# A change to a kernel

A Trainium2 kernel in Tile. Each change is traced through the code before it is run; then its result is given, and at the end why.

## The inputs

From the reference program:

~~~python
D_MODEL = 1024
BATCH = 1
SEQ = 256
DEPTH = 2
GRID_W = 64
MEM_LEN = 256
HEAD_DIM = 64
Q_BLOCK = 128
ROPE_THETA = 10000.0
LN_EPS = 1e-5
RMS_EPS = 1e-6
NA_HEADS = 4
NA_ROWS = 8
NA_COLS = 16
GQA_HEADS = 8
GQA_KV_HEADS = 2
GQA_GROUP = GQA_HEADS // GQA_KV_HEADS
MLA_HEADS = 4
MLA_Q_RANK = 256
MLA_KV_RANK = 128
MLA_NOPE = 64
MLA_ROPE = 32
MLA_V = 64
N_BRANCH = 3
A_WIDTH = NA_HEADS * HEAD_DIM
B_WIDTH = GQA_HEADS * HEAD_DIM
C_WIDTH = MLA_HEADS * MLA_V
IN_SPLITS = (A_WIDTH, A_WIDTH, A_WIDTH,
             B_WIDTH, GQA_KV_HEADS * HEAD_DIM, GQA_KV_HEADS * HEAD_DIM,
             MLA_Q_RANK, MLA_KV_RANK, MLA_ROPE,
             N_BRANCH * D_MODEL)
IN_COLS = sum(IN_SPLITS)
MEM_HEADS = 4
MEM_HEAD_DIM = D_MODEL // MEM_HEADS
D_FF = ((8 * D_MODEL // 3 + 127) // 128) * 128
N_EXPERTS = 8
TOP_K = 2
N_DENSE = (DEPTH + 1) // 2
N_MOE = DEPTH // 2
ALPHA = (2 * DEPTH) ** 0.25
BETA = (8 * DEPTH) ** -0.25
ROT_DIM = HEAD_DIM // 4
ROPE_THETA_2 = 500000.0
def setup_inputs(seed=0):
    out = dict(first_inputs(seed))
    for name, value in second_inputs(seed + 1).items():
        if name != "x":
            out[name + "_2"] = value
    return out
def setup_inputs(seed=0):
    import zlib
    import numpy as np
    out = dict(_drawn_inputs(seed))
    spreads = {}
    factors = {'na_rpb': 2.678,
     'gqa_q_norm': 7.368,
     'gqa_k_norm': 7.962,
     'mla_q_norm': 4.23,
     'mla_kv_norm': 3.431,
     'qk_norm_g_2': 3.703,
     'diff_subln_g_2': 4.268}
    for name, (base, spread) in spreads.items():
        noise = np.random.default_rng([zlib.crc32(name.encode()), seed]).standard_normal(out[name].shape)
        drawn = base * np.exp(spread * noise) if base else spread * noise
        out[name] = jnp.asarray(drawn.astype(out[name].dtype))
    for name, factor in factors.items():
        out[name] = (out[name] * factor).astype(out[name].dtype)
    return out
~~~

## The kernel

This version passes the check below. Parts that the changes do not touch are left out, as marked.

~~~python
import math
from contextlib import ExitStack, nullcontext
import numpy as np
import concourse.bass as bass
import concourse.tile as tile
from concourse import mybir
from concourse.masks import make_identity
from concourse._compat import with_exitstack
F32 = mybir.dt.float32
F32R = mybir.dt.float32r
BF16 = mybir.dt.bfloat16
I32 = mybir.dt.int32
AF = mybir.ActivationFunctionType
ALU = mybir.AluOpType
AX = mybir.AxisListType
PSUM = bass.MemoryType.PSUM
P = 128
D = 1024
S = 256
KC = D // P
DEPTH = 2
DFF = 2816
FC = DFF // P
NEXP = 8
ALPHA = (2 * DEPTH) ** 0.25
LN_EPS = 1e-5
RMS_EPS = 1e-6
NEG = -1.0e30
GONE = -3.0e38
SLOTS = 128
RAW_BUFS = 8
SPLIT_BUFS = 8
TAIL = 8
AHEAD = 4
LEAD = 30
LEAD_1 = 30
LEAD_2 = 30
T_FROM = 512
NEXT_SPLIT = 8
NEXT_RAW = 8
FF_CHUNKS = [(i, min(i + 512, DFF)) for i in range(0, DFF, 512)]
TWO_PI_PARTS_BITS = 12
def _split_const(value, bits, parts):
    out = []
    rest = value
    for _ in range(parts):
        m, e = math.frexp(rest)
        part = math.ldexp(round(math.ldexp(m, bits)), e - bits)
        out.append(part)
        rest -= part
    return out
class _Net:
    def __init__(self, ctx, tc, d, out):
        self.tc, self.nc, self.d, self.out = tc, tc.nc, d, out
        pool = lambda n, b, **k: ctx.enter_context(tc.tile_pool(name=n, bufs=b, **k))
        self.wp = pool("wp", SPLIT_BUFS)
        self.tp = pool("tp", 2)
        self.cp = pool("cp", 1)
        self.gp = pool("gp", 2)
        self.pp = pool("pp", 5)
        self.qp = pool("qp", 3)
        self.sp = pool("sp", 32)
        self.bp = pool("bp", 2)
# ... lines 64 to 67 left out
        self.early = []
        self.chain, self.ahead, self.lead, self.upto = [], 0, LEAD, AHEAD
        c, nc = self.cp, self.nc
        self.h = c.tile([P, 2, D], F32, name="h")
        self.ident = c.tile([P, P], F32, name="ident")
        make_identity(nc, self.ident)
    def const(self, name, shape, src):
        t = self.cp.tile([P] + list(shape), F32, name=name)
        self.nc.sync.dma_start(t, src)
        return t
    def load_consts(self):
        d, c, nc = self.d, self.cp, self.nc
        self.rope_c = self.const("rope_c", [2, 64], d["c_rope_c"].rearrange("(t p) c -> p t c", p=P))
        self.namask = self.const("namask", [64], d["c_namask"])
        self.cmask = c.tile([P, 3 * P], F32, name="cmask")
        self.causal = self.cmask[:, :P]
        nc.sync.dma_start(self.causal, d["c_causal"])
        nc.sync.dma_start(self.cmask[:, 2 * P:], d["c_causal"])
        nc.vector.memset(self.cmask[:, P:2 * P], 0.0)
        self.row = self.const("row", [8 + SLOTS], d["c_row"][0].partition_broadcast(P))
    def small(self, n=16, dt=F32):
        return self.sp.tile([P, 16], dt, tag="sm", name="sm")[:, :n]
    def ptile(self):
        return self.pp.tile([P, 640], F32, tag="p", name="p")
    def qtile(self):
        return self.qp.tile([P, 512], F32, tag="q", name="q")
    def mm(self):
        return self.pmm.tile([P, 512], F32, tag="mm", name="mm")
    def ps_s(self):
        return self.psS.tile([P, 2, 512], F32, tag="S", name="pS")
    def ps_t(self):
        return self.psT.tile([P, 512], F32, tag="T", name="pT")
    def new_x(self):
        T = self.tp.tile([P, 2, KC, S], F32R, tag="T", name="T")
        return T[:, 0], T[:, 1], T
    def big(self, dt=F32):
        return (self.cp.tile([P, 6144], dt, tag="G", name="G"), self.cp.tile([P, 5632], dt, tag="Z", name="Z"))
    def copy(self, out, in_):
        self.flip ^= 1
        if self.flip:
            return self.nc.scalar.copy(out, in_)
        return self.nc.vector.tensor_copy(out, in_)
    def unit(self, *pieces):
        n = sum(p.shape[2] for p in pieces)
        cuts = [sum(q.shape[2] for q in pieces[:i]) for i in range(len(pieces))]
        return self.split_unit(pieces[0].shape[1], n,
                               [(slice(None), slice(o, o + p.shape[2]), p) for o, p in zip(cuts, pieces)])
    def unit_rows(self, pieces):
        a = sum(p.shape[1] for p in pieces)
        cuts = [sum(q.shape[1] for q in pieces[:i]) for i in range(len(pieces))]
        return self.split_unit(a, pieces[0].shape[2],
                               [(slice(o, o + p.shape[1]), slice(None), p) for o, p in zip(cuts, pieces)])
    def split_unit(self, a, n, pieces):
        if self.early:
            shape, raw, parts = self.early.pop(0)
            assert shape == (a, n)
            return parts or self.split_raw(a, n, raw)
        return self.split_raw(a, n, self.load_raw(a, n, pieces))
    def load_raw(self, a, n, pieces):
        raw = self.wp.tile([P, a, n], F32, tag="raw", name="raw", bufs=RAW_BUFS)
        for rows, cols, src in pieces:
            self.nc.sync.dma_start(raw[:, rows, cols], src)
        return raw
    def split_raw(self, a, n, raw, low=None):
        nc = self.nc
        hi = self.wp.tile([P, a, n], F32R, tag="hi", name="hi")
        lo = self.wp.tile([P, a, n], F32R, tag="lo", name="lo")
        with self.tc.high_priority(offset=self.lead) if self.lead else nullcontext():
            nc.scalar.copy(hi, raw)
            if low:
                low.tensor_sub(lo, raw, hi.bitcast(F32))
            else:
                with self.behind_chain():
                    nc.vector.tensor_sub(lo, raw, hi.bitcast(F32))
        return hi, lo
    def behind_chain(self):
        if not self.chain:
            return nullcontext()
        self.ahead += 1
        return self.tc.issue_after(self.chain[0 if self.ahead <= self.upto else -1][1])
    def mm3(self, ps, a, b, first, last):
        mm = self.nc.tensor.matmul
        mm(ps, a[0], b[0], start=first, stop=False)
        mm(ps, a[0], b[1], start=False, stop=False)
        mm(ps, a[1], b[0], start=False, stop=last)
    def proj(self, X, W, pieces, evac, toks=2):
        self.projs(X, [(W, pieces, evac)], toks)
    def projs(self, X, jobs, toks=2):
        work = []
        self.upto = AHEAD * len(jobs)
        for W, pieces, evac in jobs:
            n = sum(b - a for a, b in pieces)
            per = 2 if n > 256 else 4
            work.append((n, per, evac, [
                self.unit(*[W[k * P:(k + per) * P, a:b].rearrange("(k p) n -> p k n", p=P) for a, b in pieces])
# ... lines 163 to 174 left out
        def step(t):
            if t == 0:
                units.extend(self.unit(W[k * P:(k + 2) * P, c0:c0 + 512].rearrange("(k p) n -> p k n", p=P))
                             for k in range(0, KC, 2))
            ps = self.mm()
            for k in range(KC):
                u = units[k // 2]
                self.mm3(ps, (X[0][:, k, t * P:(t + 1) * P], X[1][:, k, t * P:(t + 1) * P]),
                         (u[0][:, k % 2], u[1][:, k % 2]), k == 0, k == KC - 1)
            evac(t, ps)
        return [lambda: step(0), lambda: step(1)]
    def gate_steps(self, X, W, c0, gates):
        def on(j):
            return lambda t, ps: self.nc.scalar.activation(gates[:, t, 512 * j:512 * j + 512], ps, AF.Tanh, scale=0.5)
        return [f for j in range(6) for f in self.proj_steps(X, W, c0 + 512 * j, on(j))]
    def proj_t(self, X, W, c0, evac):
        us = [self.unit(W[k * P:(k + 4) * P, c0:c0 + 256].rearrange("(k p) n -> p k n", p=P)) for k in (0, 4)]
        ps = self.mm().rearrange("p (j s) -> p j s", j=2)
        for j in range(2):
            for k in range(KC):
                u, kk = us[k // 4], k % 4
                self.mm3(ps[:, j], (u[0][:, kk, j * P:(j + 1) * P], u[1][:, kk, j * P:(j + 1) * P]),
                         (X[0][:, k], X[1][:, k]), k == 0, k == KC - 1)
        evac(ps)
# ... lines 199 to 212 left out
    def proj_acc(self, lhs, W, kc, fin):
        tail = min(TAIL, kc)
        self.chain, self.ahead = [], 0
        both = self.ps_s()
        acc = [[both[:, 0], both[:, 1]], [self.mm(), self.mm()]]
        def step(u, k, t):
            a = lhs(k, t)
            for half in range(2):
                cs = slice(half * 512, (half + 1) * 512)
                self.mm3(acc[t][half], a, (u[0][:, 0, cs], u[1][:, 0, cs]), k == 0, k == kc - 1)
        def get(k):
            return self.unit(W[k * P:(k + 1) * P].rearrange("(k p) n -> p k n", p=P))
# ... lines 225 to 229 left out
        for t in range(2):
            for j, u in enumerate(us):
                step(u, kc - tail + j, t)
            fin(t, acc[t])
    def split_out(self, ps, hi, lo, scale=None):
        nc = self.nc
        if scale is None:
            a = nc.scalar.copy(hi, ps)
            b = nc.vector.tensor_sub(lo, ps, hi.bitcast(F32))
        else:
            a = nc.scalar.activation(hi, ps, AF.Copy, scale=scale)
            b = nc.vector.scalar_tensor_tensor(lo, ps, scale, hi.bitcast(F32), ALU.mult, ALU.subtract)
        return a.ins, b.ins
    def transpose_split(self, srcs, hi, lo, scale=None):
        ps = self.ps_t()
        n = len(srcs)
        for j, s in enumerate(srcs):
            self.nc.tensor.transpose(ps[:, j * P:(j + 1) * P], s, self.ident)
        return self.split_out(ps[:, :n * P].rearrange("p (n s) -> p n s", n=n), hi, lo, scale)
    def to_x(self, src, t, X, scale=None):
        for g in range(2):
            sl = (slice(None), slice(4 * g, 4 * g + 4), slice(t * P, (t + 1) * P))
            last = self.transpose_split([src[:, (4 * g + j) * P:(4 * g + j + 1) * P] for j in range(4)],
                                        X[0][sl], X[1][sl], scale)
        return last
# ... lines 255 to 260 left out
        for _ in range(3):
# ... lines 262 to 268 left out
    def bcast_row(self, src):
        t = self.gp.tile([P, D], F32, tag="gb", name="gb")
        self.nc.sync.dma_start(t, src.partition_broadcast(P))
        return t
    def layer_norm(self, halves, dst, g, b, sums, mid=None):
        nc = self.nc
        mid = mid or [dst[:, :512], dst[:, 512:]]
# ... lines 276 to 290 left out
        def fin(t, acc):
            x = self.h[:, t]
            parts, sums = [], self.small(2)
            for i in range(2):
                s = slice(i * 512, (i + 1) * 512)
                parts.append(self.ptile()[:, :512])
                nc.vector.scalar_tensor_tensor(parts[i], x[:, s], ALPHA, acc[i], ALU.mult, ALU.add,
                                               accum_out=sums[:, i:i + 1])
            self.layer_norm(parts, x, g, b, sums)
            self.chain.append(self.to_x(x, t, X))
# ... lines 301 to 317 left out
    def add_and_rms(self, factor, g, X):
        nc = self.nc
        def fin(t, acc):
            x = self.h[:, t]
            for i in range(2):
                s = slice(i * 512, (i + 1) * 512)
                nc.vector.scalar_tensor_tensor(x[:, s], acc[i], factor, x[:, s], ALU.mult, ALU.add)
                if g is None:
                    nc.sync.dma_start(self.out[0, t * P:(t + 1) * P, s], x[:, s])
            if g is not None:
                self.rms_to_x(t, g, X)
        return fin
    def softmax_head(self, src, dst, off, mask=None):
# ... lines 331 to 344 left out
    def causal_mask(self, off):
        return lambda t: self.cmask[:, off[t]:off[t + 1]]
    def scores(self, heads, off, causal):
        both = self.ps_s()
        scs = [both[:, j] for j in range(2)]
        for t in range(2):
            nk = P * (t + 1) if causal else S
            for sc, (q, k, v) in zip(scs, heads):
                r = sc[:, off[t]:off[t] + nk]
                rr = r.rearrange("p (a b) -> p a b", a=2) if len(k.shape) == 3 else r
                self.nc.tensor.matmul(rr, q(t), k[:, :nk] if causal else k, start=True, stop=True)
        return scs
    def divide(self, dst, rc, off):
        for t in range(2):
            s = slice(off[t], off[t + 1])
            self.nc.gpsimd.tensor_scalar(dst[:, s], dst[:, s], rc[:, t:t + 1], 1.0, ALU.mult, ALU.mult)
    def probs_t(self, prob, causal):
        nc = self.nc
        ps = self.ps_t()
# ... lines 364 to 374 left out
    def together(self, first, ready):
        self.tc.add_manual_dep(first, ready.name, mybir.DependencyInfo(mybir.DependencyClass.Sync,
                                                                       mybir.DependencyReason.DATA),
                               reason="neighbours on the array")
# ... lines 379 to 392 left out
    def interleave(self, starts, fillers):
        done, finish = 0, None
        for i, s in enumerate(starts):
            nxt = s()
            upto = (i + 1) * len(fillers) // len(starts)
            for f in fillers[done:upto]:
                f()
            done = upto
            if finish:
                finish()
            finish = nxt
        finish()
    def attend_pair(self, heads, Y, chunks, causal, mask=None, flipped=False):
        nc = self.nc
        off = [0, P, P + S] if causal else [0, S, 2 * S]
# ... lines 408 to 434 left out
    def mixer1(self, l, X):
        nc, d = self.nc, self.d
        W = d["w_in"][l]
        G, Z = self.big()
# ... lines 439 to 443 left out
        qC = self.gp.tile([P, 4, S], F32, tag="gb", name="qC")
        kC = self.gp.tile([P, 4, S], F32, tag="gb", name="kC")
        gates = G.rearrange("p (t c) -> p t c", t=2)
        Y = self.new_x()
        gain = self.bp.tile([P, 640], F32, tag="gain", name="gain", bufs=1)
        tab = self.bp.tile([P, 2, 2, 128], F32, tag="tab", name="tab", bufs=1)
# ... lines 450 to 462 left out
        def zchunks(*cuts):
            self.projs(X, [(W, [(a, b)], lambda t, ps, a=a, b=b: self.copy(z[:, t, a - 512:b - 512], ps))
                           for a, b in cuts])
# ... lines 466 to 488 left out
            def on_qk(ps, i=i):
                dst = qkA[:, 2 * i:2 * i + 2]
                if i == 0:
                    dst, ps = (a.rearrange("p j (r c) -> p j r c", c=64) for a in (dst, ps))
                    dst = dst[:, :, :, ::-1]
                nc.scalar.activation(dst, ps, AF.Copy, scale=1.0 if i else 0.125)
# ... lines 495 to 497 left out
        for t in range(2):
# ... lines 499 to 517 left out
            kpe = self.sp.tile([P, 1, 32], F32, tag="kpe", name="kpe", bufs=2)
# ... lines 519 to 550 left out
        def toks(ap):
            return lambda t: ap[:, t * P:(t + 1) * P]
        def pair_a(c):
            heads = []
            for j in range(2):
                b = slice(64 * j, 64 * j + 64)
                vo = 64 * (2 * c + j)
                heads.append((toks(qkA[b, c]), qkA[b, 2 + c], lambda kc, vo=vo: z[:, kc, vo:vo + 64]))
            return self.attend_pair(heads, Y, [(c, 0), (c, 1)], False,
                                    mask=lambda j, t: self.na_bias(l, 2 * c + j, t), flipped=True)
        def pair_b(c):
            heads = []
            pair = ((0, 5), (4, 1), (2, 7), (6, 3))[c]
            for h in pair:
                kv = slice(64 * (h // 4), 64 * (h // 4) + 64)
                vo = 896 + 64 * (h // 4)
                heads.append((toks(qB[kv, h % 4]), kB[kv], lambda kc, vo=vo: z[:, kc, vo:vo + 64]))
            return self.attend_pair(heads, Y, [(2 + h // 2, h % 2) for h in pair], False)
        def pair_c(c):
            return self.attend_pair([(toks(qC[:96, h]), kC[:96, h], lambda kc, h=h: vC[:, kc, 64 * h:64 * h + 64])
                                     for h in (2 * c, 2 * c + 1)], Y, [(6 + c, 0), (6 + c, 1)], False)
# ... lines 572 to 575 left out
    def rope_swap(self, dst, src, cc, sn, nh, half):
        nc = self.nc
        tmp = self.sp.tile([P, 4, 32], F32, tag="rp", name="rp", bufs=4)[:, :nh]
        tm2 = self.sp.tile([P, 4, 32], F32, tag="rp", name="rp", bufs=4)[:, :nh]
        n = 2 * half
        nc.vector.tensor_mul(tmp[:, :, 0:half], src[:, :, half:n], sn[:, None, 0:half].to_broadcast([P, nh, half]))
        nc.vector.tensor_mul(tmp[:, :, half:n], src[:, :, 0:half], sn[:, None, half:n].to_broadcast([P, nh, half]))
        nc.vector.tensor_mul(tm2, src, cc[:, None].to_broadcast([P, nh, n]))
        nc.vector.tensor_add(dst, tm2, tmp)
    def heads96_t(self, stg, dst, scale):
        nc = self.nc
        ps = self.ps_t()
        for h in range(4):
            nc.tensor.transpose(ps[:96, h * P:(h + 1) * P], stg[:, h * 96:(h + 1) * 96], self.ident)
        v = ps[:96].rearrange("p (h s) -> p h s", h=4)
        if scale is None:
            nc.vector.tensor_copy(dst[:96], v)
        else:
            nc.scalar.activation(dst[:96], v, AF.Copy, scale=scale)
    def na_bias(self, l, h, t):
        nc = self.nc
        rp = self.d["na_rpb"]
        b = self.bp.tile([P, 4, 64], F32, tag="bias", name="bias")
        base = (l * 4 + h) * 15 * 127
        for r2 in range(2):
            r = 2 * t + r2
            src = bass.AP(rp.tensor, base + (7 - r) * 127, [[1, 64], [127, 4], [1, 64]])
            nc.sync.dma_start(b[r2 * 64:(r2 + 1) * 64], src)
        nc.vector.tensor_add(b, b, self.namask[:, None].to_broadcast([P, 4, 64]))
        return b.rearrange("p a b -> p (a b)")
    def merge(self, Y, branches, gates):
        nc = self.nc
        self.lead = LEAD
        M = self.new_x()
# ... lines 610 to 632 left out
    def lhs_of(self, X):
        return lambda k, t: (X[0][:, k, t * P:(t + 1) * P], X[1][:, k, t * P:(t + 1) * P])
    def out_proj(self, X, W, fin):
        self.proj_acc(self.lhs_of(X), W, KC, fin)
    def mem_prep(self):
        G = self.cp.tile([P, 6144], F32R, tag="G", name="G")
        M = tuple(G[:, o:o + 2048].rearrange("p (k s) -> p k s", k=KC) for o in (0, 2048))
        for t in range(2):
            for g in range(2):
                raw = self.ptile()[:, :512]
                self.nc.sync.dma_start(raw, self.d["mem"][0, t * P:(t + 1) * P, g * 512:(g + 1) * 512])
                sl = (slice(None), slice(4 * g, 4 * g + 4), slice(t * P, (t + 1) * P))
                self.transpose_split([raw[:, j * P:(j + 1) * P] for j in range(4)], M[0][sl], M[1][sl])
        return M
    def mem_kv(self, l, M):
        d = self.d
        Z = self.cp.tile([P, 5632], F32, tag="Z", name="Z")
        self.kM = Z[:, 0:2048].rearrange("p (k s) -> p k s", k=KC)
        self.vM = Z[:, 2048:4096].rearrange("p (t c) -> p t c", t=2)
        W = d["mem_wkv"][l]
        for u in range(4):
            self.proj_t(M, W, 256 * u, lambda ps, u=u: self.copy(self.kM[:, 2 * u:2 * u + 2], ps))
        for u in range(2):
            self.proj(M, W, [(1024 + 512 * u, 1536 + 512 * u)],
                      lambda t, ps, u=u: self.copy(self.vM[:, t, 512 * u:512 * u + 512], ps))
    def mem_attn(self, l, X):
        nc, d = self.nc, self.d
        Y = self.new_x()
        off = [0, S, 2 * S]
        qs = [self.gp.tile([P, 4, S], F32, tag="gb", name="qM") for _ in range(2)]
# ... lines 663 to 666 left out
        for h in range(4):
            qM = qs[h // 2][:, 2 * (h % 2):2 * (h % 2) + 2]
            sc = self.mm()
            for t in range(2):
                for c in range(2):
                    nc.tensor.matmul(sc[:, t * S:(t + 1) * S], qM[:, c, t * P:(t + 1) * P],
                                     self.kM[:, 2 * h + c], start=c == 0, stop=c == 1)
            prob = self.ptile()[:, :512]
            rc = self.softmax_head(sc, prob, off)
            self.divide(prob, rc, off)
            pt, _ = self.probs_t(prob, False)
            yps = self.ps_t().rearrange("p (c s) -> p c s", c=2)
            for c in range(2):
                co = h * 256 + c * P
                self.pv([yps[:, c]], [pt], [lambda kc, co=co: self.vM[:, kc, co:co + P]], False)
            self.split_out(yps, Y[0][:, 2 * h:2 * h + 2], Y[1][:, 2 * h:2 * h + 2])
        return Y
    def swiglu_act(self, pa, pg, th, s):
        nc = self.nc
        nc.vector.scalar_tensor_tensor(th, th, 1.0, pa, ALU.add, ALU.mult)
        nc.vector.scalar_tensor_tensor(s, th, 0.5, pg, ALU.mult, ALU.mult)
    def ffn(self, X, wa, wg, wd, fin):
        nc = self.nc
        hi, lo = (a[:, :FC * S].rearrange("p (k s) -> p k s", k=FC) for a in self.big(F32R))
        keep = {}
        def on_a(t, ps):
            th = self.ptile()[:, :512]
            nc.scalar.activation(th, ps, AF.Tanh, scale=0.5)
            keep[t] = (ps, th)
        for c0 in range(0, T_FROM, 512):
            def on_g(t, ps, c0=c0):
                pa, th = keep[t]
                s = self.ptile()[:, :512]
                self.swiglu_act(pa, ps, th, s)
                sl = (slice(None), slice(c0 // P, c0 // P + 4), slice(t * P, (t + 1) * P))
                self.transpose_split([s[:, j * P:(j + 1) * P] for j in range(4)], hi[sl], lo[sl])
            cols = [(c0, c0 + 512)]
            self.projs(X, [(wa, cols, on_a), (wg, cols, on_g)])
        for c0 in range(T_FROM, DFF, 256):
            pa, pg, th = (self.ptile()[:, :2 * S].rearrange("p (j s) -> p j s", j=2) for _ in range(3))
            ks = slice(c0 // P, c0 // P + 2)
            self.proj_f(X, wa, c0, pa)
            nc.scalar.activation(th, pa, AF.Tanh, scale=0.5)
            self.proj_f(X, wg, c0, pg)
            self.swiglu_act(pa, pg, th, pg)
            self.split_out(pg, hi[:, ks], lo[:, ks])
        self.proj_acc(self.lhs_of((hi, lo)), wd, FC, fin)
    def route_prep(self):
        nc, d = self.nc, self.d
        area = self.bp.tile([P, 512], F32, tag="tab", name="routing", bufs=1)
        rt = area[:, 64:128].rearrange("p (k e) -> p k e", k=KC)
        nc.sync.dma_start(rt, d["moe_router"][0].rearrange("(k p) e -> p k e", p=P))
        nc.sync.dma_start(area[:, 128:256], d["c_tri"])
        trib = self.sp.tile([P, 2, P], BF16, tag="rp", name="trib", bufs=4)
        nc.vector.tensor_copy(trib[:, 0], area[:, 128:256])
        nc.vector.memset(trib[:, 1], 1.0)
        rw = self.sp.tile([P, KC, 2, NEXP], F32R, tag="rp", name="rw", bufs=4)
# ... lines 724 to 726 left out
    def route(self, X, prep):
        nc = self.nc
        area, trib, rw = prep
        sel, gate, pos = (area[:, o:o + 16].rearrange("p (t e) -> p t e", t=2) for o in (0, 16, 32))
        selb = self.sp.tile([P, 2, NEXP], BF16, tag="rp", name="selb", bufs=4)
        for t in range(2):
            tok = slice(t * P, (t + 1) * P)
            ps = self.mm()[:, :2 * NEXP]
            for k in range(KC):
                nc.tensor.matmul(ps, X[0][:, k, tok], rw[:, k].rearrange("p a e -> p (a e)"), start=k == 0, stop=False)
            for k in range(KC):
                nc.tensor.matmul(ps[:, :NEXP], X[1][:, k, tok], rw[:, k, 0], start=False, stop=k == KC - 1)
            lg, m8, two, work, nm, ex, sm, rc = (self.small(8) for _ in range(8))
            nc.vector.memset(two, -3.2e38)
# ... lines 741 to 745 left out
            with self.tc.issue_after(self.chain[1][1]):
# ... lines 747 to 750 left out
                nc.vector.reciprocal(rc[:, 0:1], sm[:, 0:1])
                nc.vector.tensor_scalar(gate[:, t], ex, rc[:, 0:1], None, ALU.mult)
        ps = self.mm()
        mm = nc.tensor.matmul
        mm(ps[:, 0:8], trib[:, 0], selb[:, 0], start=True, stop=True)
        mm(ps[:, 8:16], trib[:, 0], selb[:, 1], start=True, stop=False)
        mm(ps[:, 8:16], trib[:, 1], selb[:, 0], start=False, stop=True)
        mm(ps[:, 16:24], trib[:, 1], selb[:, 0], start=True, stop=False)
        mm(ps[:, 16:24], trib[:, 1], selb[:, 1], start=False, stop=True)
        nc.vector.tensor_copy(pos, ps[:, 0:16].rearrange("p (t e) -> p t e", t=2))
        most = self.small(1)
        mosti = self.sp.tile([P, 1], I32, tag="mosti", name="mosti", bufs=1)
        nc.vector.tensor_reduce(most, ps[:, 16:24], AX.X, ALU.max)
        self.chain.append((None, nc.vector.tensor_copy(mosti, most).ins))
        return sel, gate, pos, mosti
    def moe(self, X, prep, rows):
        nc = self.nc
        self.tc.mark_branch_hint_location("over", "LikelyTaken", [e.engine for e in (
            nc.tensor, nc.vector, nc.scalar, nc.gpsimd, nc.sync)])
        route = self.route(X, prep)
        hs = [a.rearrange("p k s -> p (k s)").rearrange("p (t c) -> p t c", t=2) for a in self.new_x()[:2]]
        over = nc.values_load(route[3][0:1, 0:1], min_val=0, max_val=S)
        for t in range(2):
            with self.tc.issue_after(self.chain[t][0]):
                nc.scalar.copy(hs[0][:, t], self.h[:, t])
            nc.gpsimd.tensor_sub(hs[1][:, t], self.h[:, t], hs[0][:, t].bitcast(F32))
        state = route[:3] + (hs, self.big(F32R))
        place = self.marks(0, state)
        early, first_tile, second = [], self.chain[0], self.chain[1][0]
        for i in range(NEXT_RAW + NEXT_SPLIT):
            c, k = divmod(i, 4)
            c0 = (c % 2) * DFF + 512 * (c // 2)
            src = self.d["moe_w_gu"][0, 0][2 * k * P:2 * (k + 1) * P, c0:c0 + 512].rearrange("(k p) n -> p k n", p=P)
            raw = self.load_raw(2, 512, [(slice(None), slice(None), src)])
            parts = None
            if i < NEXT_SPLIT:
                self.chain = [first_tile]
                with self.tc.issue_after(second) if i > 4 else nullcontext():
                    parts = self.split_raw(2, 512, raw, nc.gpsimd if i % 2 or i > 2 else None)
            early.append(((2, 512), raw, parts))
        for t in range(2):
            nc.gpsimd.tensor_scalar(self.h[:, t], self.h[:, t], ALPHA, 1.0, ALU.mult, ALU.mult)
        with self.tc.If(over > SLOTS, label="over"):
            rest = self.small(16).rearrange("p (t e) -> p t e", t=2)
            nc.vector.tensor_scalar(rest, state[2], -float(SLOTS), None, ALU.add)
            both = self.qp.tile([P, 2, 2, P], F32R, tag="q", name="both")
            rows_x = [a[:, :, :P] for a in self.new_x()[:2]]
            for e in range(NEXP):
                self.overflow(e, state, rest, both[:, 0], both[:, 1], rows_x)
        self.early = early
        self.chain = []
        first = self.gather(0, state, place)
        pair = [first]
        for e in range(NEXP):
            xg, back = pair[-1]
            more = (lambda: pair.append(self.gather(e + 1, state))) if e % 2 and e + 1 < NEXP else None
            sl = slice(e % 2 * P, (e % 2 + 1) * P)
            self.expert(e, (xg[0][:, :, sl], xg[1][:, :, sl]), back[:, e % 2], state[1], state[4], more,
                        rows if e + 1 == NEXP else None)
    def mark(self, dst, t, e, sel, pos):
        return self.nc.vector.tensor_scalar(dst, self.row[:, 8:], pos[:, t, e:e + 1],
                                            sel[:, t, e:e + 1], ALU.is_equal, ALU.mult)
    def marks(self, e0, state):
        place = self.qp.tile([P, 2, 2, P], F32R, tag="q", name="place")
        for t in range(2):
            for j in range(2):
                self.mark(place[:, t, j], t, e0 + j, state[0], state[2])
        return place
    def gather(self, e0, state, place=None):
        nc = self.nc
        hs = state[3]
        mm = nc.tensor.matmul
        first = place is not None
        if not first:
            place = self.marks(e0, state)
        back = self.qp.tile([P, 2, 2, P], F32R, tag="q", name="back")
        ps = self.ps_t().rearrange("p (e t s) -> p e t s", e=2, t=2)
        for t in range(2):
            for j in range(2):
                nc.tensor.transpose(ps[:, j, t], place[:, t, j].bitcast(F32), self.ident)
        nc.scalar.copy(back, ps)
        xg = self.new_x()
        for g in range(4):
            ps = (self.mm if first and g % 2 else self.ps_t)().rearrange("p (k s) -> p k s", k=2)
            for j in range(2):
                k = 2 * g + j
                for t in range(2):
                    for part in range(2):
                        mm(ps[:, j], hs[part][:, t, k * P:(k + 1) * P], place[:, t].rearrange("p e s -> p (e s)"),
                           start=t == 0 and part == 0, stop=t == 1 and part == 1)
            self.gathered = self.split_out(ps, xg[0][:, 2 * g:2 * g + 2], xg[1][:, 2 * g:2 * g + 2])[0]
        return xg, back
    def expert(self, e, X, back, gate, mids, more, rows):
        nc, d = self.nc, self.d
        o = e % 2 * FC * P
        hi, lo = (a[:, o:o + FC * P].rearrange("p (k s) -> p k s", k=FC) for a in mids)
        wgu = d["moe_w_gu"][0, e]
        wd = d["moe_w_down"][0, e]
        for c0, c1 in FF_CHUNKS:
            n = c1 - c0
            keep = []
            def on_a(t, ps):
                th = self.ptile()[:, :n]
                nc.scalar.activation(th, ps, AF.Tanh, scale=0.5)
                keep.append((ps, th))
            def on_g(t, ps):
                pa, th = keep[0]
                s = self.ptile()[:, :n]
                self.swiglu_act(pa, ps, th, s)
                self.transpose_split([s[:, j * P:(j + 1) * P] for j in range(n // P)],
                                     hi[:, c0 // P:c1 // P], lo[:, c0 // P:c1 // P])
            self.proj(X, wgu, [(c0, c1)], on_a, toks=1)
            self.proj(X, wgu, [(DFF + c0, DFF + c1)], on_g, toks=1)
        if more:
            more()
        y = self.y_tiles()
        for hf in range(2):
            cs = slice(hf * 512, (hf + 1) * 512)
            ps = self.mm()
            for k in range(0, FC, 2):
                u = self.unit(wd[k * P:(k + 2) * P, cs].rearrange("(k p) n -> p k n", p=P))
                for j in range(2):
                    self.mm3(ps, (hi[:, k + j], lo[:, k + j]), (u[0][:, j], u[1][:, j]), k + j == 0, k + j == FC - 1)
            if rows and hf:
                rows = rows()
            sums = self.scatter(e, hf, ps, y, back, gate, hf and rows, sums if hf else None)
    def y_tiles(self):
        return [self.gp.tile([P, D], F32R, tag="gb", name="y") for _ in range(2)]
    def scatter(self, e, hf, yps, y, back, gate, norm=None, sums=None):
        nc = self.nc
        cs = slice(hf * 512, (hf + 1) * 512)
        self.split_out(yps, y[0][:, cs], y[1][:, cs])
        sums = sums or [self.small(2) for _ in range(2)]
        for t in range(2):
            ps = self.ps_t()
            nc.tensor.matmul(ps, back[:, t], y[0][:, cs], start=True, stop=False)
            nc.tensor.matmul(ps, back[:, t], y[1][:, cs], start=False, stop=True)
            x = self.h[:, t, cs]
            nc.vector.scalar_tensor_tensor(x, ps, gate[:, t, e:e + 1], x, ALU.mult, ALU.add,
                                           accum_out=sums[t][:, hf:hf + 1])
        if norm:
            for t in range(2):
                norm(t, sums[t])
        return sums
    def overflow(self, e, state, rest, place, back, X):
        nc, d = self.nc, self.d
        hs, mids = state[3], state[4]
        mm = nc.tensor.matmul
        for t in range(2):
            self.mark(place[:, t], t, e, state[0], rest)
        hi, lo = (a[:, :FC * P].rearrange("p (k s) -> p k s", k=FC) for a in mids)
        xh, xl = X
        for g in range(2):
            ps = self.ps_t().rearrange("p (k s) -> p k s", k=4)
            for j in range(4):
                k = 4 * g + j
                for t in range(2):
                    for part in range(2):
                        mm(ps[:, j], hs[part][:, t, k * P:(k + 1) * P], place[:, t],
                           start=t == 0 and part == 0, stop=t == 1 and part == 1)
            self.split_out(ps, xh[:, 4 * g:4 * g + 4], xl[:, 4 * g:4 * g + 4])
        ps = self.ps_t()
        for t in range(2):
            nc.tensor.transpose(ps[:, t * P:(t + 1) * P], place[:, t].bitcast(F32), self.ident)
        nc.scalar.copy(back, ps[:, :S].rearrange("p (t s) -> p t s", t=2))
        def weights(src):
            n = src.shape[1]
            raw = self.ptile()[:, :n]
            wh, wl = (self.pp.tile([P, 640], F32R, tag="p", name="w")[:, :n] for _ in range(2))
            nc.sync.dma_start(raw, src)
            nc.scalar.copy(wh, raw)
            nc.vector.tensor_sub(wl, raw, wh.bitcast(F32))
            return wh, wl
        wgu, wd = d["moe_w_gu"][0, e], d["moe_w_down"][0, e]
        for c0, c1 in FF_CHUNKS:
            n = c1 - c0
            pa, pg = self.mm()[:, :n], self.mm()[:, :n]
            for ps, o in ((pa, 0), (pg, DFF)):
                for k in range(KC):
                    self.mm3(ps, (xh[:, k], xl[:, k]), weights(wgu[k * P:(k + 1) * P, o + c0:o + c1]),
                             k == 0, k == KC - 1)
            th, s = (self.gp.tile([P, D], F32, tag="gb", name="act")[:, :n] for _ in range(2))
            nc.scalar.activation(th, pa, AF.Tanh, scale=0.5)
            self.swiglu_act(pa, pg, th, s)
            self.transpose_split([s[:, j * P:(j + 1) * P] for j in range(n // P)],
                                 hi[:, c0 // P:c1 // P], lo[:, c0 // P:c1 // P])
        yps = self.ps_s()
        yps = [yps[:, 0], yps[:, 1]]
        for k in range(FC):
            for hf in range(2):
                cs = slice(hf * 512, (hf + 1) * 512)
                self.mm3(yps[hf], (hi[:, k], lo[:, k]), weights(wd[k * P:(k + 1) * P, cs]), k == 0, k == FC - 1)
        y = self.y_tiles()
        for hf in range(2):
            self.scatter(e, hf, yps[hf], y, back, state[1])
    def rope_tables2(self):
        nc, d = self.nc, self.d
        posi = self.bp.tile([P, 2], I32, tag="posi", name="posi", bufs=1)
        posf = self.bp.tile([P, 2, 1], F32, tag="posf", name="posf", bufs=1)
        nc.sync.dma_start(posi, d["positions_2"][0].rearrange("(t p) -> p t", p=P))
        nc.vector.tensor_copy(posf.rearrange("p t o -> p (t o)"), posi)
        self.cs2 = self.cp.tile([P, 2, 2, 8], F32, name="cs2")
        r = self.small(16).rearrange("p (t c) -> p t c", t=2)
        k = self.small(16).rearrange("p (t c) -> p t c", t=2)
        nc.vector.tensor_mul(r, posf.to_broadcast([P, 2, 8]), self.row[:, None, 0:8].to_broadcast([P, 2, 8]))
        two_pi = 2.0 * math.pi
        magic = 1.5 * 2.0 ** 23
        for period in (two_pi * 512.0, two_pi):
            nc.vector.tensor_scalar(k, r, 1.0 / period, None, ALU.mult)
            nc.vector.tensor_scalar(k, k, magic, None, ALU.add)
            nc.vector.tensor_scalar(k, k, magic, None, ALU.subtract)
            for part in _split_const(period, TWO_PI_PARTS_BITS, 4):
                nc.vector.scalar_tensor_tensor(r, k, -part, r, ALU.mult, ALU.add)
        lim = 3.1415925
        nc.vector.tensor_scalar(r, r, lim, -lim, ALU.min, ALU.max)
        nc.scalar.activation(self.cs2[:, :, 1], r, AF.Sin)
        nc.vector.scalar_tensor_tensor(k, r, -1.0, r, ALU.mult, ALU.max)
        nc.vector.tensor_scalar(k, k, -1.0, math.pi / 2.0, ALU.mult, ALU.add)
        nc.scalar.activation(self.cs2[:, :, 0], k, AF.Sin)
    def rms_heads(self, x, nh, gains):
        nc = self.nc
        n = nh * 64
        sq = self.ptile()[:, :n]
        ss, v = self.small(nh), self.small(nh)
        nc.scalar.activation(sq.rearrange("p (h c) -> p h c", h=nh), x, AF.Square)
        nc.vector.tensor_reduce(ss, sq.rearrange("p (h c) -> p h c", h=nh), AX.X, ALU.add)
        nc.vector.tensor_scalar(v, ss, 1.0 / 64.0, RMS_EPS, ALU.mult, ALU.add)
        r = self.rsqrt(v, nh)
        nc.vector.tensor_mul(x, x, r[:, :, None].to_broadcast([P, nh, 64]))
        for h0, k, g in gains:
            nc.vector.tensor_mul(x[:, h0:h0 + k], x[:, h0:h0 + k], g[:, None].to_broadcast([P, k, 64]))
    def rope2(self, x, nh, t):
        nc = self.nc
        ta = self.sp.tile([P, 8, 2, 8], F32, tag="rp", name="r2", bufs=4)[:, :nh]
        tb = self.sp.tile([P, 8, 2, 8], F32, tag="rp", name="r2", bufs=4)[:, :nh]
# ... lines 986 to 994 left out
    def heads_t(self, stg, dst, nq):
        nc = self.nc
        ps = self.ps_t()
        for j in range(4):
            nc.tensor.transpose(ps[:, j * P:(j + 1) * P], stg[:, j * P:(j + 1) * P], self.ident)
        v = ps.rearrange("p (j s) -> p j s", j=4)
        if nq:
            nc.scalar.activation(dst[:, :nq], v[:, :nq], AF.Copy, scale=0.125)
        if nq < 4:
            self.copy(dst[:, nq:], v[:, nq:])
    def mixer2(self, l, X):
        nc, d = self.nc, self.d
        W = d["w_in_2"][l]
        G, Z = self.big()
# ... lines 1009 to 1017 left out
        qC = self.gp.tile([P, 4, S], F32, tag="gb", name="qC")
        kC = self.gp.tile([P, 4, S], F32, tag="gb", name="kC")
        Y = self.new_x()
        lam_init = 0.8 - 0.6 * math.exp(-0.3 * l)
        gain = self.bp.tile([P, 640], F32, tag="gain", name="gain", bufs=1)
        nc.sync.dma_start(gain[:, 0:384], d["qk_norm_g_2"][l].rearrange("a b -> (a b)").partition_broadcast(P))
        nc.sync.dma_start(gain[:, 384:512], d["diff_subln_g_2"][l].partition_broadcast(P))
        gq = [gain[:, 64 * i:64 * i + 64] for i in range(6)]
        sub = gain[:, 384:512]
        nc.vector.tensor_scalar(sub, sub, 1.0 - lam_init, None, ALU.mult)
        lp = self.bp.tile([P, 256], F32, tag="tab", name="lp", bufs=1)
        nc.sync.dma_start(lp, d["lambda_params_2"][l].rearrange("a b -> (a b)").partition_broadcast(P))
        lpv = lp.rearrange("p (a b c) -> p a b c", a=2, b=2)
        prod = gain[:, 512:640].rearrange("p (a c) -> p a c", a=2)
        nc.vector.tensor_mul(prod, lpv[:, :, 0], lpv[:, :, 1])
        ls, le, nlam = self.small(2), self.small(2), self.sp.tile([P, 1], F32, tag="nlam", name="nlam", bufs=1)
# ... lines 1034 to 1036 left out
        wis = [self.sp.tile([P, 8], F32, tag="wi", name="wi", bufs=2) for _ in range(2)]
        def on_a(t, ps):
            stg = self.ptile()
            sv = stg[:, :512].rearrange("p (h c) -> p h c", h=8)
            nc.scalar.copy(stg[:, :320], ps[:, :320])
            nc.scalar.copy(stg[:, 320:384], ps[:, 384:448])
            nc.scalar.copy(vA[:, t], ps[:, 320:384])
            nc.scalar.activation(wis[t], ps[:, 448:456], AF.Copy, scale=512.0 ** -0.5)
            self.rms_heads(sv[:, 0:5], 5, [(0, 4, gq[0]), (4, 1, gq[1])])
            self.rope2(sv[:, 0:6], 6, t)
            nc.vector.tensor_copy(stg[:, 384:448], stg[:, 320:384])
            nc.vector.tensor_copy(stg[:, 448:512], stg[:, 256:320])
            self.heads_t(stg, qkA[:, :, t * P:(t + 1) * P], 2)
        def on_qi(t, ps):
            stg = self.ptile()[:, :512]
            nc.scalar.copy(stg, ps)
            self.rope2(stg.rearrange("p (h c) -> p h c", h=8), 8, t)
            self.heads_t(stg, qI[:, :, t * P:(t + 1) * P], 0)
        def on_qkb(t, ps):
            stg = self.ptile()[:, :512]
            sv = stg.rearrange("p (h c) -> p h c", h=8)
            nc.scalar.copy(stg, ps)
            self.rms_heads(sv, 8, [(0, 4, gq[2]), (4, 4, gq[3])])
            self.rope2(sv, 8, t)
            self.heads_t(stg, qkB[:, :, t * P:(t + 1) * P], 2)
        def on_c(dst, g, nq):
            def f(t, ps):
                stg = self.ptile()[:, :512]
                sv = stg.rearrange("p (h c) -> p h c", h=8)
                nc.scalar.copy(stg, ps)
                self.rms_heads(sv, 8, [(0, 8, g)])
                self.rope2(sv, 8, t)
                self.heads_t(stg, dst[:, :, t * P:(t + 1) * P], nq)
            return f
# ... lines 1071 to 1076 left out
        for t in range(2):
# ... lines 1078 to 1080 left out
            for h0 in range(0, 8, at_once):
                both = self.ps_s()
                n = at_once // 2
                for h in range(h0, h0 + at_once):
                    b, i = 64 * (h % 2), (h - h0) // 2
                    nc.tensor.matmul(both[:, h % 2, i * nk:(i + 1) * nk], qI[b:b + 64, h // 2, t * P:(t + 1) * P],
                                     qkA[b:b + 64, 3 - h % 2, :nk], start=True, stop=True)
                for i in range(n):
                    rl = self.ptile()[:, :2 * nk].rearrange("p (a k) -> p a k", a=2)
                    nc.scalar.activation(rl, both[:, :, i * nk:(i + 1) * nk], AF.Relu)
                    for j in range(2):
                        h = h0 + 2 * i + j
                        if h == 0:
                            nc.vector.tensor_scalar(acc, rl[:, j], wis[t][:, 0:1], None, ALU.mult)
                        else:
                            nc.vector.scalar_tensor_tensor(acc, rl[:, j], wis[t][:, h:h + 1], acc, ALU.mult, ALU.add)
            dg = isc[:, off[t + 1] - P:off[t + 1]]
# ... lines 1098 to 1110 left out
        def toks(ap):
            return lambda t: ap[:, t * P:(t + 1) * P]
        def pair_b(c):
            heads = []
            for j in range(2):
                b = slice(64 * j, 64 * j + 64)
                vo = 64 * (2 * c + j)
                heads.append((toks(qkB[b, c]), qkB[b, 2 + c], lambda kc, vo=vo: vB[:, kc, vo:vo + 64]))
            off = [0, P, P + S]
            return self.attend_pair(heads, Y, [(2 + c, 0), (2 + c, 1)], True,
                                    mask=lambda j, t: self.causal_mask(off)(t))
        def pair_a(c):
            heads = []
            for j in range(2):
                b = slice(64 * j, 64 * j + 64)
                heads.append((toks(qkA[b, c]), qkA[b, 2 + j], lambda kc: vA[:, kc]))
            return self.attend_pair(heads, Y, [(c, 0), (c, 1)], True, mask=lambda j, t: isc[:, off[t]:off[t + 1]])
# ... lines 1128 to 1155 left out
        def finish():
            pt, _ = self.probs_t(probs[0], True)
            hs = slice(h * P, (h + 1) * P)
            ps = self.ps_t()
            mm(ps[:, 0:P], pt[:, 0:P], vC[:, 0, hs], start=True, stop=True)
            mm(ps[:, P:2 * P], pt[:, P:2 * P], vC[:, 0, hs], start=True, stop=False)
            mm(ps[:, P:2 * P], pt[:, 2 * P:3 * P], vC[:, 1, hs], start=False, stop=True)
            for t in range(2):
                nc.scalar.copy(outs[t][:, hs], ps[:, t * P:(t + 1) * P])
# ... lines 1165 to 1179 left out
    def embed(self):
# ... lines 1181 to 1188 left out
        X = self.new_x()
# ... lines 1190 to 1200 left out
    def ln_rows(self, l, i):
        return self.bcast_row(self.d["ln_g"][l, i]), self.bcast_row(self.d["ln_b"][l, i])
    def block1_layer(self, l, X):
        nc, d = self.nc, self.d
        M = self.mixer1(l, X)
        mem = self.mem_prep()
        X = self.new_x()
        self.out_proj(M, d["w_out"][l], self.post_norm(*self.ln_rows(l, 0), X))
        self.mem_kv(l, mem)
        Y = self.mem_attn(l, X)
        prep = self.route_prep() if l else None
        X = self.new_x()
# ... lines 1213 to 1219 left out
        def rows():
            g, b, g2 = (self.wp.tile([P, 1, D], F32, tag="raw", name="rows", bufs=RAW_BUFS)[:, 0] for _ in range(3))
            for r, src in ((g, d["ln_g"][l, 2]), (b, d["ln_b"][l, 2]), (g2, d["norm_g_2"][0, 0])):
                nc.sync.dma_start(r, src.partition_broadcast(P))
            Xn.extend(self.new_x())
            def norm(t, sums):
                x = self.h[:, t]
                self.layer_norm([x[:, :512], x[:, 512:]], x, g, b, sums, [self.ptile()[:, :512] for _ in range(2)])
                self.rms_to_x(t, g2, Xn)
            return norm
        self.moe(X, prep, rows)
        self.ahead = 0
        return Xn
    def block2_layer(self, l, X):
        d = self.d
        def ffn(i, X, fin):
            self.ffn(X, d["ffn_w_gate_2"][l, i], d["ffn_w_up_2"][l, i], d["ffn_w_down_2"][l, i], fin)
        Xn = self.new_x()
        ffn(0, X, self.add_and_rms(0.5, self.bcast_row(d["norm_g_2"][l, 1]), Xn))
        M = self.mixer2(l, Xn)
        X = self.new_x()
# ... lines 1241 to 1247 left out
    def run(self):
        X = self.embed()
        for l in range(DEPTH):
            X = self.block1_layer(l, X)
        for l in range(DEPTH):
            X = self.block2_layer(l, X)
@with_exitstack
def tile_net(ctx: ExitStack, tc: tile.TileContext, d, out):
    _Net(ctx, tc, d, out).run()
_INS = ["x", "mem", "emb_ln_g", "emb_ln_b", "w_in", "na_rpb", "gqa_q_norm", "gqa_k_norm", "mla_q_norm",
# ... lines 1258 to 1261 left out
_OUTS = [((1, 256, 1024), "float32")]
# ... lines 1263 to 1266 left out
    def axial(rot):
        n = rot // 4
        inv = (f(10000.0) ** (-np.arange(n, dtype=f) / f(n))).astype(f)
        ang = np.concatenate([row[:, None] * inv, col[:, None] * inv], axis=1).astype(f)
        c, s = np.cos(ang.astype(np.float64)), np.sin(ang.astype(np.float64))
        return np.concatenate([c, c, -s, s], axis=1).astype(f)
# ... lines 1273 to 1288 left out
def arrays_of(inputs):
    arrays = {n: np.ascontiguousarray(inputs[n]) for n in _INS}
    arrays["na_rpb"] = np.pad(arrays["na_rpb"], ((0, 0), (0, 0), (0, 0), (48, 48)))
    arrays.update(constants())
    return arrays
def kernel(**inputs):
# ... lines 1295 to 1298 left out
    for name, a in arrays_of(inputs).items():
        feeds[f"in_{name}_dram"] = a
        d[name] = nc.dram_tensor(f"in_{name}_dram", a.shape, mybir.dt.from_np(a.dtype), kind="ExternalInput").ap()
    outs = [nc.dram_tensor(f"out_{i}_dram", s, mybir.dt.from_np(np.dtype(t)), kind="ExternalOutput").ap()
# ... lines 1303 to 1308 left out
~~~

## The check

Each version is built for the chip and then run in the instruction-level simulator with its race detector on. The run must end, and the outputs must be finite and agree with the reference within bounds. A version can fail by a data race, a semaphore race, a deadlock, NaN or inf, wrong values, a read of memory that it has not written, or a refusal by the build. The simulator fills memory that was never written with NaN and refuses most reads of bytes that still belong to an earlier tile. Tile gives a tile its slot at its first write; tiles of one tag take their slots in the order in which the code first writes them, while other ready work may be reordered; a deadlock over slots is found when the kernel is built.

## Change 1, to the kernel above

~~~diff
--- before.py
+++ after.py
@@ -38,7 +38,8 @@
 T_FROM = 512
 NEXT_SPLIT = 8
 NEXT_RAW = 8
-FF_CHUNKS = [(i, min(i + 512, DFF)) for i in range(0, DFF, 512)]
+NEXT_GB = 2
+FF_CHUNKS = [(i, i + 512) for i in range(0, 2048, 512)] + [(2048, 2432), (2432, DFF)]
 TWO_PI_PARTS_BITS = 12
 def _split_const(value, bits, parts):
     out = []
@@ -777,11 +778,15 @@
         state = route[:3] + (hs, self.big(F32R))
         place = self.marks(0, state)
         early, first_tile, second = [], self.chain[0], self.chain[1][0]
-        for i in range(NEXT_RAW + NEXT_SPLIT):
+        for i in range(NEXT_RAW + NEXT_SPLIT + NEXT_GB):
             c, k = divmod(i, 4)
             c0 = (c % 2) * DFF + 512 * (c // 2)
             src = self.d["moe_w_gu"][0, 0][2 * k * P:2 * (k + 1) * P, c0:c0 + 512].rearrange("(k p) n -> p k n", p=P)
-            raw = self.load_raw(2, 512, [(slice(None), slice(None), src)])
+            if i < NEXT_RAW + NEXT_SPLIT:
+                raw = self.load_raw(2, 512, [(slice(None), slice(None), src)])
+            else:
+                raw = self.gp.tile([P, 2, 512], F32, tag="gb", name="ahead")
+                nc.sync.dma_start(raw, src)
             parts = None
             if i < NEXT_SPLIT:
                 self.chain = [first_tile]
~~~

### Trace

1. The diff, hunk by hunk.
 - Constants: `NEXT_GB = 2` is new. `FF_CHUNKS` becomes four 512-wide chunks, then (2048, 2432) and (2432, 2816). It is read in `expert` and `overflow`.
 - `moe`: the early loop runs to 8 + 8 + 2 = 18 trips instead of 16.
 - `moe`: for i = 16, 17 the load goes to `self.gp.tile([P, 2, 512], F32, tag="gb", name="ahead")` with its own `nc.sync.dma_start(raw, src)`. Tag "gb" has 2 slots (`self.gp = pool("gp", 2)`).

2. Do the new chunks cover the width? 2048 + 384 = 2432 and 2432 + 384 = 2816 = DFF. In 128s they are 16:19 and 19:22, with 22 = FC. `transpose_split` gets n // P = 3 sources and uses 384 of 512 PSUM columns, inside one bank. A `wp` unit is 2 × 384 = 768 elements under the tag's 1024, since `per = 2 if n > 256 else 4`. In `overflow`, `weights` slices 384 of 640. All closed by these shapes.

3. Do the early entries match what `expert(0)` asks for? Trip 0: c = 0, k = 0, rows 0:256, c0 = 0. Trip 7: c = 1, k = 3, c0 = 2816. Trip 16: c = 4, k = 0, c0 = 1024, rows 0:256. Trip 17: rows 256:512. `expert` asks for four (2, 512) units per projection: chunk 0 a, chunk 0 g, chunk 1 a, chunk 1 g, then chunk 2 a from column 1024. Entries 16 and 17 are its first two units, and `assert shape == (a, n)` holds. The data are right.

4. Space and operands: an "ahead" tile holds 1024 F32, 4096 bytes, as do the `[P, D]` tiles of "gb", so the pool does not grow. The source and destination of the DMA are both [128, 2, 512]. The later `nc.scalar.copy(hi, raw)` and subtraction read SBUF F32, the bytes that this DMA wrote.

5. Who releases the two "ahead" tiles? For i = 16, 17, `parts = None`, so nothing in the early loop reads them. The only reader is `return parts or self.split_raw(a, n, raw)` in `split_unit`, reached from `expert(0, ...)`, when entries 0 to 15 have been popped. Both "gb" slots are held from the early loop until then.

6. Does anything else write a "gb" tile first in between? Between the loop and `expert` stands `with self.tc.If(over > SLOTS, label="over")`, with `overflow` for 8 experts. There: `th, s = (self.gp.tile([P, D], F32, tag="gb", name="act")[:, :n] for _ in range(2))`, then `y = self.y_tiles()`, two more "gb" tiles. The code is traced into the block whatever `over` is at run time. So the first write of `th`, `nc.scalar.activation(th, pa, AF.Tanh, scale=0.5)`, needs a slot that an "ahead" tile holds.

7. Could the scheduler move the splits of entries 16 and 17 ahead of the If to free the slots? They need "hi" and "lo" slots, 8 each (`SPLIT_BUFS = 8`). Entries 0 to 7 take all eight through the early `split_raw`. Those go free only when the matmuls of `expert(0)` have read them. Entry 16 is the 17th unit, so it needs the matmuls of nine of the sixteen entries before it done.

8. Could these matmuls come before the If? They read `xg` from `gather(0, state, place)`, whose `xg = self.new_x()` has tag "T". Inside the If, `rows_x` is also a `new_x()`, first written by `split_out` in `overflow`, earlier in code. Tiles of a tag are first written in code order, so `xg` comes after the If's `rows_x`. The If is also scheduled as one discrete unit, so a part of it cannot run, let the splits through and then continue.

9. The chain closes: `th` in the If waits for an "ahead" release; that waits for `split_raw` of entry 16 or 17; that waits for a "hi" slot; that waits for `expert(0)` matmuls; those wait for `xg`; that waits for the If. The entries in "raw" have no such cycle: `overflow` loads weights into "pp" tiles and never writes tag "raw".

10. Remaining place: earlier "gb" holders are the normalisation rows, `qC` and `kC` of `mixer1`, and `qM`, whose readers precede `moe` where printed; part of `block1_layer` is left out. This does not alter the cycle.

11. Weighing: chunks, indices and space are sound. The slot cycle through "gb" stands on every schedule and is met when slots are allocated, before any simulation. The forecast is a deadlock found at the build.

Verdict before the run: it deadlocks (chance of passing: 4 in 100).

### Result

The version deadlocked.

~~~text
DeadlockException: Deadlock detected!
Tile gain_34488 (needed by I-34489, InstDMACopy from kernel.py::1028) is waiting for a slot of tag 'gain' (without tag= or offset=, a tile's tag is its name) of pool 'bp' (bufs=1); all of that tag's slots are held by gain_28890.
Tile lp_28894 (needed by I-28895, InstDMACopy from kernel.py::1034) is waiting for a slot of tag 'tab' of pool 'bp' (bufs=1); all of that tag's slots are held by routing_7618.
Tile hi_19479 (needed by I-19481, InstTensorCopy from kernel.py::137) is waiting for a slot of tag 'hi' (without tag= or offset=, a tile's tag is its name) of pool 'wp' (bufs=8); all of that tag's slots are held by hi_7988, hi_7994, hi_8000, hi_8006, hi_8012, hi_8018, hi_8024, hi_8030.
Tile act_8251 (needed by I-8056, BassTileConditionalBlock from kernel.py::798) is waiting for a slot of tag 'gb' of pool 'gp' (bufs=2); all of that tag's slots are held by ahead_8050, ahead_8052.
Tile raw_19581 (needed by I-19582, InstDMACopy from kernel.py::130) is waiting for a slot of tag 'raw' (without tag= or offset=, a tile's tag is its name) of pool 'wp' (bufs=8); all of that tag's slots are held by raw_8034, raw_8036, raw_8038, raw_8040, raw_8042, raw_8044, raw_8046, raw_8048.
If the tiles on a line above must be live at the same time, raise bufs= for their tag or give some of them another tag.
  line 1309, in kernel: with tile.TileContext(nc) as tc:
~~~

## Trying a fix

Steps 5, 6 and 9 hold. `act_8251` is the `th`/`s` tile of step 6, needed by conditional block I-8056; `ahead_8050` and `ahead_8052` hold both "gb" slots. `overflow` must take nothing from "gb", its `y_tiles()` included.

~~~diff
--- before.py
+++ after.py
@@ -800,7 +800,9 @@
             nc.vector.tensor_scalar(rest, state[2], -float(SLOTS), None, ALU.add)
             both = self.qp.tile([P, 2, 2, P], F32R, tag="q", name="both")
-            rows_x = [a[:, :, :P] for a in self.new_x()[:2]]
+            flat = [a.rearrange("p k s -> p (k s)") for a in self.new_x()[:2]]
+            rows_x = [a[:, :D].rearrange("p (k s) -> p k s", k=KC) for a in flat]
+            y = [a[:, D:] for a in flat]
             for e in range(NEXP):
-                self.overflow(e, state, rest, both[:, 0], both[:, 1], rows_x)
+                self.overflow(e, state, rest, both[:, 0], both[:, 1], rows_x, y)
         self.early = early
         self.chain = []
@@ -898,5 +900,5 @@
                 norm(t, sums[t])
         return sums
-    def overflow(self, e, state, rest, place, back, X):
+    def overflow(self, e, state, rest, place, back, X, y):
         nc, d = self.nc, self.d
         hs, mids = state[3], state[4]
@@ -935,5 +937,5 @@
                     self.mm3(ps, (xh[:, k], xl[:, k]), weights(wgu[k * P:(k + 1) * P, o + c0:o + c1]),
                              k == 0, k == KC - 1)
-            th, s = (self.gp.tile([P, D], F32, tag="gb", name="act")[:, :n] for _ in range(2))
+            th, s = (self.ptile()[:, :n] for _ in range(2))
             nc.scalar.activation(th, pa, AF.Tanh, scale=0.5)
             self.swiglu_act(pa, pg, th, s)
@@ -946,5 +948,4 @@
                 cs = slice(hf * 512, (hf + 1) * 512)
                 self.mm3(yps[hf], (hi[:, k], lo[:, k]), weights(wd[k * P:(k + 1) * P, cs]), k == 0, k == FC - 1)
-        y = self.y_tiles()
         for hf in range(2):
             self.scatter(e, hf, yps[hf], y, back, state[1])
~~~

The block now takes no "gb" slot, so it can run while both "ahead" tiles wait. Each half of its "T" tile holds 2048 elements: 1024 for the rows, 1024 for `y`, and no pool grows. The new load is on "p": `th` and `s` plus the three tiles of `weights` make exactly its five slots, in an order that always frees. The remaining risk is a fault hidden behind the deadlock, such as one in left-out lines of `projs`; passing is likely. Chance of passing: 83 in 100.

The patched version passed the check.

The run confirms that the build finds no deadlock and that the check passes; the patched version was not run on a chip. The patch cures the fault for the check and keeps all of the change. "must take nothing from "gb"" is too strong: another tag for "ahead" would also break the cycle, if the memory allows it. What it gives up is room in "p", shared with `weights`. The printed result does not show whether the block's body ran.

## Why change 1 failed

A Tile `If` is placed as one unit, so every slot that a tile inside it needs must come free without work that can only follow the block. This rests on Tile's handling of conditional blocks and on first writes of a tag going in code order. Before the change `overflow` wrote the same "gb" tiles, but no unread "gb" load stood across the block.

On a chip. The build stops while the instructions are being ordered, so no program exists and nothing reaches a chip.

The trace in hindsight. The forecast was right. Steps 5 to 9 decided it, and they hold. The message prints two of their links, the "gb" slots and the eight held "hi" tiles. The "T" link of step 8 is not in the message; it rests on the code and on Tile's first-write order. Recounted: 18 trips; trip 16 gives column 1024; two chunks of 384; 4096 bytes a tile; the 17th "hi" tile does need nine of the sixteen before it released, with eight slots. Step 3's order of units rests partly on left-out lines of `projs`, and step 10 on those of `block1_layer`. The patched version leaves the chunks and the early loads as the change wrote them and passes, which bears out their values.

To carry over. When a prefetch borrows a tag and its tiles stay unread across a Tile `If`, look for writes of that tag inside the block, even if it rarely runs, count the slots left for them, and if these are too few, check whether the tiles' readers can be scheduled before it.
